# A change to a kernel

A Trainium2 kernel in raw Bass for eight cores. Each change is traced through the code before it is run; then its result is given, and at the end why.

## The inputs

From the reference program:

~~~python
D_MODEL = 1024
BATCH = 16
SEQ = 2048
DEPTH = 1
MOBA_HEADS = 8
MOBA_HEAD_DIM = 64
MOBA_BLOCK = 256
MOBA_TOPK = 3
MOBA_Q_CHUNK = 16
MOBA_WIDTH = MOBA_HEADS * MOBA_HEAD_DIM
DIFF_HEADS = 4
DIFF_HEAD_DIM = 64
DIFF_Q_BLOCK = 128
DIFF_WIDTH = DIFF_HEADS * 2 * DIFF_HEAD_DIM
N_BRANCHES = 2
IN_COLS = 3 * MOBA_WIDTH + 3 * DIFF_WIDTH + N_BRANCHES * D_MODEL
D_FF = -(-8 * D_MODEL // (3 * 256)) * 256
NORM_EPS = 1e-6
SUBLN_EPS = 1e-5
ALIBI_MAX_BIAS = 8.0
NEG = -1e30
def setup_inputs(seed: int = 0) -> dict:
    key = jax.random.key(seed)
    ks = jax.random.split(key, 17)
    L, D = DEPTH, D_MODEL
    def normal(k, shape, scale):
        return jax.random.normal(k, shape, dtype=jnp.float32) * scale
    def gain(k, n):
        return 1.0 + normal(k, (L, n), 0.05)
    return {
        'x': normal(ks[0], (BATCH, SEQ, D), 1.0),
        'norm_mix_pre_g': gain(ks[1], D),
        'w_in': normal(ks[2], (L, D, IN_COLS), D ** -0.5),
        'w_branch_a': normal(ks[3], (L, MOBA_WIDTH, D), MOBA_WIDTH ** -0.5),
        'w_branch_b': normal(ks[4], (L, DIFF_WIDTH, D), DIFF_WIDTH ** -0.5),
        'lam_q1': normal(ks[5], (L, DIFF_HEAD_DIM), 0.1),
        'lam_k1': normal(ks[6], (L, DIFF_HEAD_DIM), 0.1),
        'lam_q2': normal(ks[7], (L, DIFF_HEAD_DIM), 0.1),
        'lam_k2': normal(ks[8], (L, DIFF_HEAD_DIM), 0.1),
        'diff_subln_g': gain(ks[9], 2 * DIFF_HEAD_DIM),
        'w_out': normal(ks[10], (L, D, D), D ** -0.5),
        'norm_mix_post_g': gain(ks[11], D),
        'norm_ffn_pre_g': gain(ks[12], D),
        'w_gate': normal(ks[13], (L, D, D_FF), D ** -0.5),
        'w_up': normal(ks[14], (L, D, D_FF), D ** -0.5),
        'w_down': normal(ks[15], (L, D_FF, D), D_FF ** -0.5),
        'norm_ffn_post_g': gain(ks[16], D),
    }
~~~

## The kernel

This version passes the check below. Parts that the changes do not touch are left out, as marked.

~~~python
import numpy as np
import ml_dtypes
import concourse.bass as bass
import concourse.mybir as mybir
from concourse.bass_utils import run_bass_kernel_spmd
F32 = mybir.dt.float32
BF16 = mybir.dt.bfloat16
AF = mybir.ActivationFunctionType
ALU = mybir.AluOpType
AX = mybir.AxisListType
T = 2048
D = 1024
# ... lines 13 to 17 left out
MBANK = ((0, 1, 5, 2), (3, 4, 6, 7))
# ... lines 19 to 25 left out
    def alloc(self, name, shape, dtype):
        nbytes = 2 if dtype == BF16 else 4
        sz = nbytes
        for s in shape[1:]:
            sz *= s
        off = self.ptr
        self.ptr = (off + sz + 31) // 32 * 32
        assert self.ptr <= self.top, ("SBUF overflow", name, self.ptr, self.top)
        self.n += 1
        return self.nc.alloc_sbuf_tensor_at("%s_%d" % (name, self.n), list(shape), dtype, offset=off)
    def mark(self):
        return self.ptr
    def reset(self, m):
        self.ptr = m
# ... lines 40 to 50 left out
    hi = (256 * (pos // 256)).astype(np.float32)
    lo = (pos % 256).astype(np.float32)
# ... lines 53 to 85 left out
        self.g, self.mp, self.c, self.n, self.ch = g, mp, c, n, ch
        self.first, self.last = n == 0, n == c
# ... lines 88 to 91 left out
UNITS = [u for g in range(8) for u in group_units(g)]
NU = len(UNITS)
CHUNK_END = [0] * 128
# ... lines 95 to 103 stand in the diff
    return step[:3] if step[0] in PARTS else step
def opens(step):
    return step[0] in SINGLE or (step[0] in PARTS and step[3] == 0)
def closes(step):
    return step[0] in SINGLE or (step[0] in PARTS and step[3] == PARTS[step[0]] - 1)
def proj(kind, g, c):
    return [(kind, g, c, p) for p in range(PARTS[kind])]
def guard(g, a, qts):
    return [("gr", g, a, qt, pc) for qt in qts for pc in range(qt // 4 + 1)]
def spread(steps, lo, hi):
    return [(lo + (hi - lo) * i / len(steps), st) for i, st in enumerate(steps)]
# ... lines 115 to 119 left out
    for half, lo, hi in ((0, 5, 13), (1, 14, 30)):
        steps = guard(0, 0, range(8 * half, 8 * half + 8))
        for i, st in enumerate(steps):
# ... lines 123 to 128 left out
class Pass:
    def __init__(self, eng, bank, prev):
        self.eng, self.bank, self.prev, self.number = eng, bank, prev, 0
def columns(n):
# ... lines 133 to 142 stand in the diff
        self.free, self.holder = {5: 0.0, 6: 0.0, 7: 0.0}, {5: None, 6: None, 7: None}
# ... lines 144 to 149 stand in the diff
        self.table[key] = Pass(eng, bank, self.holder[bank])
# ... lines 151 to 156 left out
        bank = 7
        for step in EARLY:
# ... lines 159 to 167 left out
        for half in range(2):
            self.done["rows", 0, 0, half] = 0.0
    def needs(self, step):
        kind = step[0]
        if kind == "qk":
            u = UNITS[step[1]]
            out = [("exp", step[1] - 3)] if step[1] >= 3 else []
            return out + ([("rows", u.g, u.mp, u.c // 4)] if u.n == 0 else [])
# ... lines 176 to 182 stand in the diff
                return []
            out = [("qk" if kind != "v" else "pv", 72 * (g - 1) - 1)] if g >= 2 else []
# ... lines 185 to 218 left out
        self.busy[eng] = max(self.busy[eng], t) + dur
        return self.busy[eng] + self.SEM
    def bias_rows(self, g):
        done = self.done
        if 2 <= g < 8 and ("mt", g - 1, 0, 1) in done and ("qk", 72 * (g - 1) - 1) in done:
            done["bias", g] = max(done["mt", g - 1, 0, 1], done["qk", 72 * (g - 1) - 1]) + 4.5
    def place(self, step):
        self.order.append(step)
        done, kind, t = self.done, step[0], self.start(step)
# ... lines 228 to 256 left out
        else:
            if opens(step):
                bank = min(self.free, key=lambda i: self.free[i])
                self.register(step, bank)
                self.free[bank] = 1e9
# ... lines 262 to 268 stand in the diff
                self.number(step)
                dur = {"q": 1.19, "k": 1.19, "v": 0.6, "mt": 0.27, "yt": 0.6, "gr": 0.155 + 0.00105 * width,
                       "ks": 0.3, "nt": 1.03}.get(kind, 0.69)
                end = self.after(n.eng, self.pe + self.TO_PSUM, dur)
# ... lines 273 to 279 stand in the diff
                    done["read", step[1]] = self.pe
    def queues(self):
        done = self.done
        qs = {name: [] for name in ("nx", "nt", "hs", "proj", "gate", "gr", "yt", "qk", "pv")}
        for g in range(8):
            done["wsl", g] = 0.0
        if self.first:
# ... lines 287 to 293 stand in the diff
        for g in range(8):
# ... lines 295 to 312 stand in the diff
            lag = 6.3 if is_diff(g) else 3.3
            qs["yt"] += [(at + 72 + (36 + (b + 1) * (2 * b + 3) if b < 3 else 72) + lag, ("yt", g, b)) for b in range(4)]
# ... lines 315 to 326 stand in the diff
            return late + (50 if self.busy["act"] - self.pe < self.ACT_LEAD else 5)
        if name == "gr":
            return late + (35 if self.busy["dve"] - self.pe < self.DVE_LEAD else 3.2)
        return late + 40 if name == "pv" else late + 30 if name in ("gate", "yt") else 0.88 * late + 10
    def beside(self, qs, i):
# ... lines 332 to 334 left out
        if qs["nx"]:
            r = qs["nx"][0][1][1]
            waiting = qs["nt"] and ("hn", qs["nt"][0][1][1]) in self.done
# ... lines 338 to 349 left out
    def run(self):
        qs = self.queues()
        i = 0
        while any(qs.values()) or self.later:
# ... lines 354 to 356 left out
            for name, queue in qs.items():
                if name in ("nx", "hs") or not queue:
                    continue
                at, step = queue[0]
# ... lines 361 to 388 left out
    for it in range(2 * NF):
# ... lines 390 to 410 left out
    for seq in range(nseq):
        out += [("o", seq, k) for k in range(16)]
        for half in range(2):
# ... lines 414 to 417 left out
def build(nseq=2):
    nc = bass.Bass("TRN2", target_bir_lowering=False)
    def din(name, shape, dt=F32):
        return nc.dram_tensor(name, list(shape), dt, kind="ExternalInput").ap()
# ... lines 422 to 443 left out
    w_in_r4 = w_in.rearrange("(kc p) (a n) -> p kc a n", p=128, n=128)
# ... lines 445 to 450 left out
    ar = Arena(nc, nc.sbuf_base, nc.sbuf_top)
    ps = nc.alloc_psum_tensor("ps", [128, 8, 512], F32)
# ... lines 453 to 463 left out
    TST = [ar.alloc("tst", [128, D], F32) for _ in range(2)]
# ... lines 465 to 478 left out
    REG = [ar.alloc("reg", [128, 8, T], BF16) for _ in range(2)]
# ... lines 480 to 483 left out
    wgu_mark = ar.mark()
    WGU = [ar.alloc("wgu", [128, 8, 512], BF16) for _ in range(2)]
# ... lines 486 to 491 stand in the diff
    ar.reset(work)
    QK.append([ar.alloc("qk", [128, T], BF16) for _ in range(4)])
# ... lines 494 to 504 left out
    ind = [ar.alloc("ind", [65, 512], BF16) for _ in range(4)]
# ... lines 506 to 519 left out
    WM = [ar.alloc("wm", [128, 24, 128], BF16) for _ in range(2)]
# ... lines 521 to 530 left out
    SA = [ar.alloc("sa", [128, 512], F32) for _ in range(2)]
    SB_ = [ar.alloc("sb", [128, 512], F32) for _ in range(2)]
    assert ar.mark() <= merge_end
    TA = [TST[0][:, 512 * i:512 * i + 512] for i in range(2)]
    TB = [TST[1][:, 512 * i:512 * i + 512] for i in range(2)]
# ... lines 536 to 541 left out
    sem = nc.alloc_semaphore
# ... lines 543 to 554 left out
    s_rs = sem("row_scales")
# ... lines 556 to 561 stand in the diff
    s_pact = sem("passes_done_for_act")
    s_pdve = sem("passes_done_for_dve")
    s_eact = sem("passes_emptied_by_act")
    s_edve = sem("passes_emptied_by_dve")
# ... lines 566 to 569 left out
    s_qk = sem("scores")
    s_exp = sem("probabilities")
    s_pv = sem("weighted_sums")
    s_rl = sem("sum_reciprocals")
    s_fin = sem("chunks_normalised")
# ... lines 575 to 579 left out
    s_yt = sem("last_y_transposed")
    s_ytc = sem("last_y_copied")
    s_wm = [sem("merge_weights_%d" % i) for i in range(2)]
    s_wo = sem("w_out_loaded")
    s_mm = sem("merge_gate_products")
    s_mb = sem("merge_branch_products")
    s_sg = sem("merge_gates")
    s_mt = sem("merged_steps")
# ... lines 588 to 612 left out
    def rows_loaded(e, what, seq, k):
        rows, sem_, value = rows_landed(what, seq, k)
# ... lines 615 to 617 left out
        what, seq, k = LOADS[i]
# ... lines 619 to 630 left out
        half, r = divmod(n - 16, 52)
# ... lines 632 to 634 left out
    def emptied(e, seq, key):
        e.wait_ge(*emptying(seq, key))
    def emptying(seq, key):
        n = PLAN[seq].table[key]
        return (s_eact if n.eng == "act" else s_edve), BASE[seq][n.eng] + n.number
    def made(e, seq, key):
        e.wait_ge(*making(seq, key))
    def making(seq, key):
        n = PLAN[seq].table[key]
        return (s_pact if n.eng == "act" else s_pdve), BASE[seq][n.eng] + n.number
    def down_read(e, seq, t):
        e.wait_ge(s_pt, 3 * (16 * (seq - 1) + t) + 2)
    def transposed(e, sems, seq, k):
        e.wait_ge(sems, 16 * (seq - 1) + k + 1)
    def accumulators(ch):
        return ps[:, 3 + ch % 2, :].rearrange("p (t d) -> p t d", t=2)
    def program_pe(e):
# ... lines 652 to 660 left out
        def y_transposes(seq, g, b, bank):
            psb = ps[:, bank, :].bitcast(BF16)
            for t in range(4):
                ins = e.transpose(out=psb[:, t * 128:(t + 1) * 128], in_=YG[g % 2][:, 4 * b + t, :], identity=ident[:])
                if t == 0 and is_diff(g):
                    ins._wait_ge(s_dy, 32 * seq + 8 * (g // 2) + 2 * b + 2)
                elif t == 0:
                    ins._wait_ge(s_fin, 128 * seq + 16 * g + 8 + 2 * b + 2)
            return ins
# ... lines 670 to 680 left out
        def scores(seq, what):
# ... lines 682 to 689 left out
            for j, (col, q0, nq) in enumerate(u.parts):
# ... lines 691 to 693 left out
                if us >= 3 and j == 0:
                    ins._wait_ge(s_exp, us - 2)
                if u.last:
                    ins = e.matmul(ps[:, sb, col:col + 128], lhsT=ident[:], rhs=negtri[:], start=False, stop=True)
            ins.then_inc(s_qk, 1)
        def weighted_sum(seq, what):
# ... lines 700 to 703 left out
            acc = accumulators(u.ch)
            v0, w = (0, 129) if is_diff(u.g) else ((0, 65), (65, 65))[u.mp]
# ... lines 706 to 714 stand in the diff
                e.wait_ge(s_fin, chs - 1)
            begun = not u.first
            for j, (col, q0, nq) in enumerate(u.parts):
                for t in range(q0 // 128, 2):
# ... lines 719 to 722 left out
                    if j == 0 and t == 0:
                        ins._wait_ge(s_exp, us + 1)
                    begun = True
            ins.then_inc(s_pv, 1)
        def attention_pass(seq, step):
            kind, g = step[0], step[1]
            hT = REG[seq % 2]
# ... lines 730 to 732 left out
            free = None
            if opens(step) and n.prev:
                free = emptying(seq, n.prev)
# ... lines 736 to 739 left out
            if kind in ("q", "k"):
                _, _, c, part = step
                if part == 0:
                    if g == 0 and seq == 0:
                        emptied(e, 0, ("nt", 4 * c + 3))
                    elif g == 0:
                        transposed(e, s_trc, seq, 4 * c + 3)
                    if kind == "q" and c == 0:
                        e.wait_ge(s_wsl[p], 48 * (4 * seq + g // 2 + 1))
                w0 = 0 if kind == "q" else 128
                for kc in (2 * part, 2 * part + 1):
                    ins = e.matmul(ps[:, bank, :], lhsT=w[:, kc, w0:w0 + 128], rhs=hT[:, kc, c * 512:(c + 1) * 512],
# ... lines 752 to 757 stand in the diff
                tt = 4 * c + i
                for kc in range(4 * (part % 2), 4 * (part % 2) + 4):
                    ins = e.matmul(ps[:, bank, i * 128:(i + 1) * 128], lhsT=hT[:, kc, tt * 128:(tt + 1) * 128],
                                   rhs=w[:, kc, 256:384], start=(kc == 0), stop=(kc == 7))
                    if part == 0 and kc == 0 and free:
                        ins._wait_ge(*free)
            elif kind == "ks":
                e.wait_ge(s_wsl[p], 48 * (4 * seq + g // 2 + 1))
                e.wait_ge(s_hs, 10 * (seq + 1))
                for kc in range(8):
                    for h in range(2):
                        ins = e.matmul(ps[:, bank, 0:8], lhsT=w[:, kc, 128:256], rhs=hsx[:, h, kc, :],
                                       start=(kc == 0 and h == 0), stop=(kc == 7 and h == 1))
                        if kc == 0 and h == 0 and free:
                            ins._wait_ge(*free)
# ... lines 773 to 779 stand in the diff
                if a == 0 and c == 2:
                    e.wait_ge(s_qkx[p], 64 * (4 * seq + g // 2 + 1))
                if a == 0:
                    emptied(e, seq, ("q", g, c))
                ins = e.matmul(ps[0:72, bank, :], lhsT=diffw[a][:, :], rhs=QK[p][a][0:72, c * 512:(c + 1) * 512],
                               start=True, stop=True)
                if free:
                    ins._wait_ge(*free)
            elif kind == "gm":
                _, _, a, c = step
                if free:
                    e.wait_ge(*free)
                for hh in range(2):
                    cs = slice(hh * 256, (hh + 1) * 256)
# ... lines 794 to 818 left out
            elif kind == "yt":
                if free:
                    e.wait_ge(*free)
                ins = y_transposes(seq, g, step[2], bank)
            elif kind == "nt":
                if free:
                    e.wait_ge(*free)
                ins = norm_transposes(seq, step[1], bank)
            else:
                _, _, a, hf = step
# ... lines 829 to 835 stand in the diff
            if closes(step):
                ins.then_inc(s_pact if n.eng == "act" else s_pdve, 1)
        e.wait_ge(s_ident, 16)
        for seq in range(nseq):
            hT, yT = REG[seq % 2], REG[1 - seq % 2]
            for step in PLAN[seq].order:
                if step[0] == "qk":
                    scores(seq, step[1])
                elif step[0] == "pv":
# ... lines 845 to 883 stand in the diff
            h2T = hT
            for k in range(16):
                for hf in range(2):
                    for kc in range(8):
# ... lines 888 to 891 left out
                        elif hf == 0 and kc == 0:
                            ins._wait_ge(s_mt, 96 * seq + (93 if k == 0 else 96))
# ... lines 894 to 897 left out
            for entry in FFN[seq]:
# ... lines 899 to 909 left out
                elif kind == "gu":
# ... lines 911 to 919 left out
                    cs = slice(half * 1024 + c2 * 512, half * 1024 + (c2 + 1) * 512)
# ... lines 921 to 948 left out
        ins = e.activation(out=junk[:], in_=src, func=AF.Square, accum_out=ss[:, 0:1])
        ins._wait_ge(s_source, value)
        ins.then_inc(s_done, 1)
        ins = e.activation(out=ss[:, 1:2], in_=ss[:, 0:1], func=AF.Ln, scale=1.0 / D, bias=epsD[:, 0:1])
        ins._wait_ge(s_done, 3 * k + 1)
        ins.then_inc(s_done, 1)
        ins = e.activation(out=ss[:, 1:2], in_=ss[:, 1:2], func=AF.Exp, scale=-0.5)
        ins._wait_ge(s_done, 3 * k + 2)
        ins.then_inc(s_done, 1)
    def program_act(e):
# ... lines 959 to 1009 left out
        for seq in range(nseq):
            for step in PLAN[seq].order:
# ... lines 1012 to 1025 left out
                elif kind == "fb":
                    ch = step[1]
# ... lines 1028 to 1031 left out
                    for t in range(2):
                        ins = e.activation(out=dSQ[:, t, :], in_=dY[:, 2 * c + t, :], func=AF.Square,
                                           accum_out=dSS[f % 2][:, t:t + 1])
                        if t == 0:
                            ins._wait_ge(s_fin, 128 * seq + ch + 1)
                        ins.then_inc(s_dq, 1)
                    ins = e.activation(out=dRS[f % 4][:], in_=dSS[f % 2][:], func=AF.Ln, scale=1.0 / 128,
                                       bias=epsS[:, 0:1])
                    ins._wait_ge(s_dq, 2 * f + 2)
                    ins.then_inc(s_drs, 1)
                    ins = e.activation(out=dRS[f % 4][:], in_=dRS[f % 4][:], func=AF.Exp, scale=-0.5, bias=ln08[:, 0:1])
                    ins._wait_ge(s_drs, 2 * f + 1)
# ... lines 1044 to 1061 stand in the diff
                row_scale(e, ps[:, pair(k):pair(k) + 2, :].rearrange("p b n -> p (b n)"), 16 * seq + k, SSO, s_ors,
# ... lines 1063 to 1105 left out
        ins = e.tensor_tensor(out=tst[:], in0=tst[:], in1=resid, op=ALU.add)
        ins._wait_ge(s_done, 3 * k + 2)
        ins.then_inc(s_done, 1)
    def program_dve(e):
# ... lines 1110 to 1112 left out
        def first_constants():
            for sl in range(2):
                e.memset(pmax[sl][:], LOWEST).then_inc(s_vv1, 1)
                e.memset(nmax[sl][:], 0.0).then_inc(s_vv1, 1)
            e.memset(VV[0][:, :, 0:130:129], 1.0).then_inc(s_vv1, 1)
        def second_constants():
# ... lines 1119 to 1126 stand in the diff
                x_k, gain, hn = XFIRST[k], GAF, HNF[k % 2]
# ... lines 1128 to 1164 left out
        def negated_maxima(seq, step):
# ... lines 1166 to 1169 left out
            ins._wait_ge(*emptying(seq, ("gr", g, a, 8 * b + 7, 2 * b + 1)))
# ... lines 1171 to 1174 left out
            ins = e.scalar_tensor_tensor(out=nmax[a][:, b, 8:16], in0=rm, scalar=-1.0, in1=nmax[a][:, b, 0:8],
                                         op0=ALU.mult, op1=ALU.subtract)
            ins._wait_ge(s_nm, 3 * m + 2)
# ... lines 1178 to 1184 stand in the diff
            if kind == "nt":
                ins = e.tensor_copy(out=REG[0][:, :, g * 128:(g + 1) * 128],
                                    in_=ps[:, bank, :].bitcast(BF16).rearrange("p (k t) -> p k t", k=8))
                ins._wait_ge(*full)
                ins.then_inc(s_edve, 1)
            elif kind == "gr":
# ... lines 1191 to 1193 left out
                ins._wait_ge(*full)
                ins.then_inc(s_edve, 1)
            elif kind == "ks":
                e.wait_ge(*full)
                e.tensor_copy(out=ksum[0][:], in_=ps[0:64, bank, 0:8])
                e.tensor_copy(out=ksum[1][:], in_=ps[64:128, bank, 0:8]).then_inc(s_edve, 1)
                emptied(e, seq, step)
                for i in range(2):
                    e.tensor_tensor(out=diffw[i][0:64, 0:64].rearrange("p (n m) -> p n m", m=8),
# ... lines 1203 to 1208 stand in the diff
                                      scalar2=None, op0=ALU.is_gt)
                ins._wait_ge(*full)
                ins.then_inc(s_edve, 1)
            else:
# ... lines 1213 to 1216 left out
                ins._wait_ge(*full)
                ins.then_inc(s_edve, 1)
        def finish_chunk(seq, ch):
            g, mp, c = ch // 16, (ch % 16) // 8, ch % 8
            chs = 128 * seq + ch
            acc = accumulators(ch)
# ... lines 1223 to 1242 left out
            else:
# ... lines 1244 to 1249 left out
                e.wait_ge(s_fin, chs - 7)
# ... lines 1251 to 1254 left out
                e.scalar_tensor_tensor(out=dY[:, 2 * c + 1, :], in0=acc[:, 1, 1:129],
                                       scalar=rlam[c % 2][:, 1:2], in1=dY[:, 2 * c + 1, :],
                                       op0=ALU.mult, op1=ALU.add).then_inc(s_fin, 1)
# ... lines 1258 to 1264 stand in the diff
                    norm_rows(0, step[1])
                elif kind == "hs":
                    block_sum(0, step[1])
                elif kind == "lam":
                    e.wait_ge(s_lamt, 16)
                    lamtv = lamt[:].rearrange("p (a b d) -> p a b d", a=2, b=2)
                    e.tensor_tensor(out=lamp[:].rearrange("p (a d) -> p a d", a=2), in0=lamtv[:, :, 0, :],
                                    in1=lamtv[:, :, 1, :], op=ALU.mult).then_inc(s_lam, 1)
# ... lines 1273 to 1287 left out
            for step in range(32):
                j, c = divmod(step, 4)
# ... lines 1290 to 1300 stand in the diff
            e.wait_ge(s_mt, 96 * (seq + 1))
# ... lines 1302 to 1311 left out
            for entry in FFN[seq]:
# ... lines 1313 to 1319 left out
                elif kind == "es":
                    e.wait_ge(s_gu, 176 * (seq + 1))
# ... lines 1322 to 1328 stand in the diff
                    empty_pass(seq + 1, what)
# ... lines 1330 to 1352 left out
            if seq + 1 < nseq:
                e.wait_ge(s_dn, 16 * (seq + 1))
        all_end(e)
    def program_pool(e):
        def group_weights(g):
            a0 = 12 + g // 2 if is_diff(g) else g // 2
            for i3 in range(3):
                e.dma_start(out=WSL[g % 2][:, :, i3 * 128:(i3 + 1) * 128],
                            in_=w_in_r4[:, :, a0 + 4 * i3, :]).then_inc(s_wsl[g % 2], 16)
        def next_weights(seq, g):
# ... lines 1363 to 1368 stand in the diff
            e.dma_start(out=wm[:, 0:4, :], in_=w_a_r[:, :, js:js + 128]).then_inc(s_wm[j % 2], 16)
            e.dma_start(out=wm[:, 4:8, :], in_=w_b_r[:, :, js:js + 128]).then_inc(s_wm[j % 2], 16)
            e.dma_start(out=wm[:, 8:16, :], in_=w_in_r[:, :, 3072 + js:3072 + js + 128]).then_inc(s_wm[j % 2], 16)
            e.dma_start(out=wm[:, 16:24, :], in_=w_in_r[:, :, 4096 + js:4096 + js + 128]).then_inc(s_wm[j % 2], 16)
        def gate_up_weights(fp):
            w = WGU[fp % 2]
            e.dma_start(out=w[:, :, 0:256], in_=w_gate_r[:, :, 256 * fp:256 * fp + 256]).then_inc(s_wgu[fp % 2], 16)
            e.dma_start(out=w[:, :, 256:512], in_=w_up_r[:, :, 256 * fp:256 * fp + 256]).then_inc(s_wgu[fp % 2], 16)
        def diff_outputs(seq, g):
            if g >= 2:
                made(e, seq, ("yt", g - 2, 3))
            for c in range(8):
# ... lines 1381 to 1383 left out
                ins._wait_ge(s_fin, 128 * seq + 16 * g + 8 + c + 1)
                ins.then_inc(s_dg, 1)
                e.wait_ge(s_dg, f + 1)
                ins = e.tensor_tensor(out=YG[g % 2][:, 2 * c:2 * c + 2, :], in0=dYG[c % 2][:],
                                      in1=dRS[f % 4][:].unsqueeze(2).to_broadcast([128, 2, 128]), op=ALU.mult)
                ins._wait_ge(s_drs, 2 * f + 2)
                ins.then_inc(s_dy, 1)
        group_weights(0)
        e.wait_ge(s_hn, 8)
# ... lines 1393 to 1398 stand in the diff
            next_weights(seq, 3)
# ... lines 1400 to 1406 left out
                e.dma_start(out=woT[:, 4 * hf:4 * hf + 4, :], in_=w_out_r[:, 4 * hf:4 * hf + 4, :]).then_inc(s_wo, 16)
# ... lines 1408 to 1419 stand in the diff
                for fp in range(NFP):
# ... lines 1421 to 1425 left out
                                    in_=w_down_r[:, 2 * fp:2 * fp + 2, :]).then_inc(s_wd, 16)
            if seq + 1 < nseq:
                e.wait_ge(s_hn, 16 * (seq + 2))
                e.wait_ge(s_tr, 16 * (seq + 1))
                group_weights(0)
        all_end(e)
    def program_sp(e):
        def bias_rows(seq, g):
            hA, hB = (8 + g // 2, 8 + g // 2) if is_diff(g) else (g - 1, g)
            q = QK[g % 2]
            if g >= 2:
                e.wait_ge(s_qk, seq * NU + 72 * (g - 1))
# ... lines 1438 to 1457 left out
            e.dma_start(out=XIN[i % 3][:], in_=src[seq, k * 128:(k + 1) * 128, :]).then_inc(s_x[i % 3], 16)
# ... lines 1459 to 1469 stand in the diff
            e.wait_ge(s_dn, 16 * seq)
# ... lines 1471 to 1557 left out
~~~

## The check

Each version is built for the chip and then run in the instruction-level simulator with its race detector on. The run must end, and the outputs must be finite and agree with the reference within bounds. A version can fail by a data race, a semaphore race, a deadlock, NaN or inf, wrong values, a read of memory that it has not written, or a refusal by the build. The simulator fills memory that was never written with NaN and refuses most reads of bytes that still belong to an earlier tile. The race detector takes semaphore waits and drains, with what follows from them, as order. Queue order serves between TensorE's matmuls and transposes, except in the row-tile case below; on another engine it does not order a compute instruction's write after an earlier compute instruction's read, whatever the distance. It also counts as data races, when nothing orders them, two engines on one PSUM bank and 32-partition quadrant, reads included; two matmuls from different row tiles of one tiling mode into one bank and quadrant; and two Pool instructions in which different Q7 cores both read or both write the same 16 partitions, the cores being counted from each operand's start partition. A wait on an engine's compute instruction covers its earlier compute instructions. Most reads of SBUF or PSUM bytes last written under another tensor's name are refused, padding included.

## Change 1, to the kernel above

~~~diff
--- before.py
+++ after.py
@@ -95,9 +95,18 @@
 for _i, _u in enumerate(UNITS):
     CHUNK_END[_u.ch] = _i + 1
 AHEAD = 2
-PARTS = {"q": 4, "k": 4, "v": 8}
+PARTS = {"q": 4, "k": 4, "v": 8, "ge": 4}
 SINGLE = ("ks", "gi", "gm", "gr", "mt", "yt", "nt")
-EMPTIED_BY_DVE = ("ks", "gi", "gm", "gr", "nt")
+EMPTIED_BY_DVE = ("ks", "gi", "gm", "gr", "nt", "ge")
+EARLY_GATES = 5
+GATE_ORDER = [0, 1, 2, 5, 3, 6, 4] + list(range(7, 32))
+GATE_PLACE = {step: i for i, step in enumerate(GATE_ORDER)}
+def merge_order():
+    out = [("gate", 5), ("branch", 0), ("y", 0), ("gate", 6)] + [("branch", k) for k in range(1, 6)]
+    for k in range(7, 32):
+        out += [("gate", k), ("branch", k - 1)]
+    return out + [("branch", 31)]
+MERGE_ORDER = merge_order()
 def is_pass(step):
     return step[0] in PARTS or step[0] in SINGLE
 def pass_key(step):
@@ -133,10 +142,13 @@
     return 0.0035 + 0.000416 * n
 class Schedule:
     SEM, TO_PSUM = 0.10, 0.27
-    ACT_LEAD, DVE_LEAD, READY = 0.31, 1.14, 0.02
-    PROJ_EARLY, OTHER_EARLY = 11.06, 29.0
+    PLACES = {True: (0.31, 1.14, 0.02, 11.06, 29.0, 0.5, 29.85, 66.71, 36.0, 72.1, 11.0, 35.5, 37.3, 41.8),
+              False: (0.31, 1.14, 0.02, 11.06, 29.0, 0.5, 29.85, 66.71, 36.0, 72.1, 11.0, 35.5, 37.3, 41.8)}
     def __init__(self, first):
         self.first = first
+        (self.ACT_LEAD, self.DVE_LEAD, self.READY, self.PROJ_EARLY, self.OTHER_EARLY, self.QK_FROM, self.QK_TO, self.V_TO,
+         guard_a, guard_b, self.GUARD_HALF, self.GUARD_SPAN, mask_a, mask_b) = self.PLACES[first]
+        self.GUARD_FROM, self.MASK_LAG = (guard_a, guard_b), (mask_a, mask_b)
         self.order, self.table, self.count = [], {}, {"act": 0, "dve": 0}
         self.pe, self.busy = 0.0, {"act": 0.0, "dve": 0.0, "pool": 0.0}
         self.done = {("nm", -1, 0, 0): 0.0}
@@ -144,6 +156,9 @@
         self.later = []
         if not first:
             self.take_early()
+            self.busy["act"], self.busy["dve"], self.free[5] = 2.0, 5.1, 3.5
+            done = self.done
+            done["acc", 0], done["acc", 1] = 0.0, 3.5
     def register(self, step, bank):
         key = pass_key(step)
         eng = "dve" if step[0] in EMPTIED_BY_DVE else "act"
@@ -176,7 +191,11 @@
         if kind == "pv":
             u = UNITS[step[1]]
             out = [("exp", step[1]), ("v", u.g, u.n // 2)]
+            if u.first and u.ch < 2 and not self.first:
+                out.append(("acc", u.ch))
             return out + ([("fin", u.ch - 2)] if u.first and u.ch >= 2 else [])
+        if kind == "ge":
+            return [] if step[3] else [("pv", 503)]
         if kind in PARTS:
             _, g, c, part = step
             if part:
@@ -262,7 +281,7 @@
             n = self.table[pass_key(step)]
             width = min(512, 128 * (step[3] + 1) - 512 * step[4]) if kind == "gr" else 512
             diagonal = columns(128) if kind == "gr" and step[4] == step[3] // 4 else 0
-            self.pe = t + {"q": 2 * columns(512), "k": 2 * columns(512), "v": 4 * columns(128), "ks": 0.5,
+            self.pe = t + {"ge": 2 * columns(512), "q": 2 * columns(512), "k": 2 * columns(512), "v": 4 * columns(128), "ks": 0.5,
                            "gi": columns(512), "gm": 2 * columns(256), "gr": columns(width) + diagonal,
                            "mt": columns(128), "yt": 4 * columns(128), "nt": 8 * columns(128)}[kind]
             if closes(step):
@@ -273,7 +292,7 @@
                 self.free[n.bank] = end
                 done[pass_key(step)] = self.after(n.eng, 0.0, 0.55) if kind == "ks" else end
                 if kind == "mt":
-                    done[("rows",) + step[1:]] = end + 3.6
+                    done[("rows",) + step[1:]] = end + 3.9
                     if step[2:] == (0, 1):
                         self.bias_rows(step[1] + 1)
                 if kind == "nt":
@@ -287,7 +306,7 @@
             qs["nx"] = [(-99, ("nx", r)) for r in range(16)]
             qs["nt"] = [(-99, ("nt", r)) for r in range(16)]
             qs["hs"] = [(2 * n, ("hs", n)) for n in range(8)]
-            done["wsl", 0], done["wsl", 1], done["bias", 0], done["bias", 1] = 16.0, 30.0, 28.0, 60.0
+            done["wsl", 0], done["wsl", 1], done["bias", 0], done["bias", 1] = 22.0, 60.0, 24.0, 60.0
             qs["proj"] += [(-8, st) for c in range(4) for kind in "qkv" for st in proj(kind, 0, c)]
         else:
             done["wsl", 1], done["bias", 0], done["bias", 1] = 8.0, 0.0, 4.0
@@ -295,18 +314,18 @@
             at = 72 * (g - 1)
             if g >= 1:
                 qk = [st for c in range(4) for kind in "qk" for st in proj(kind, g, c)]
-                qs["proj"] += spread(qk, at + 0.5, at + 29.85)
-                qs["proj"] += spread([st for c in range(4) for st in proj("v", g, c)], at + 29.85, at + 66.71)
+                qs["proj"] += spread(qk, at + self.QK_FROM, at + self.QK_TO)
+                qs["proj"] += spread([st for c in range(4) for st in proj("v", g, c)], at + self.QK_TO, at + self.V_TO)
             if not is_diff(g):
                 qs["gate"].append((at + 3.2, ("ks", g)))
-                for a, lag in ((0, 37.3), (1, 41.8)):
+                for a, lag in enumerate(self.MASK_LAG):
                     for i, c in enumerate((2, 3)):
                         qs["gate"] += [(at + lag + 0.9 * i, ("gi", g, a, c)), (at + lag + 2.2 + 0.9 * i, ("gm", g, a, c))]
             for a in range(2):
                 if g == 0 and a == 0 and not self.first:
                     continue
-                begin = -60 if g == 0 and a == 0 else at + 36.0 if a == 0 else at + 72.1
-                for half, lo, hi in ((0, 0.0, 11.0), (1, 11.0, 35.5)):
+                begin = -60 if g == 0 and a == 0 else at + self.GUARD_FROM[a]
+                for half, lo, hi in ((0, 0.0, self.GUARD_HALF), (1, self.GUARD_HALF, self.GUARD_SPAN)):
                     steps = guard(g, a, range(8 * half, 8 * half + 8))
                     qs["gr"] += spread(steps, begin + lo, begin + hi) if begin > -60 else [(-6, st) for st in steps]
                     qs["gr"] += [(begin + hi, ("nm", g, a, half)), (begin + hi + 1.6, ("mt", g, a, half))]
@@ -315,12 +334,15 @@
         qs["gate"].sort(key=lambda p: p[0])
         qs["yt"].sort(key=lambda p: p[0])
         qs["yt"].pop()
+        qs["ge"] = [(10 ** 6, st) for i in range(EARLY_GATES) for half in range(2) for st in proj("ge", i, half)]
         qs["qk"] = [(i - AHEAD, ("qk", i)) for i in range(NU)]
         qs["pv"] = [(i, ("pv", i)) for i in range(NU)]
         return qs
     def rank(self, name, step, late):
         if step[0] == "mt":
             return 100
+        if name == "ge":
+            return -1000
         if name == "nt":
             return 90
         if name == "qk":
@@ -486,6 +508,8 @@
     sg_mark = ar.mark()
     SG = [ar.alloc("sg", [128, 512], F32) for _ in range(2)]
     ar.reset(wgu_mark)
+    GST = [[ar.alloc("gates", [128, 512], F32) for _ in range(2)] for _ in range(EARLY_GATES)]
+    ar.reset(wgu_mark)
     QK = [[ar.alloc("qk", [128, T], BF16) for _ in range(4)]]
     assert ar.mark() == sg_mark
     VV = [ar.alloc("vv", [128, 16, 130], BF16)]
@@ -556,6 +580,7 @@
     s_hn = sem("normed_rows")
     s_tr = sem("transposed")
     s_trc = sem("transposes_copied")
+    s_ind = sem("indicator_ones")
     s_vv1 = sem("ones_beside_v")
     s_wsl = [sem("group_weights_%d" % i) for i in range(2)]
     s_qkx = [sem("bias_rows_%d" % i) for i in range(2)]
@@ -706,9 +731,9 @@
             if u.mp == 0 and u.n == u.c and u.c % 2 == 0:
                 emptied(e, seq, ("v", u.g, u.c // 2))
             if what == 0:
-                e.wait_ge(s_vv1, 12 * seq + 5)
+                e.wait_ge(s_vv1, 8 * seq + 5)
             if what == 72:
-                e.wait_ge(s_vv1, 12 * seq + 12)
+                e.wait_ge(s_vv1, 8 * seq + 8)
             if seq >= 1 and u.ch < 2 and u.first:
                 down_read(e, seq, 14 + u.ch % 2)
             if u.first and chs >= 2:
@@ -752,6 +777,16 @@
                                    start=(kc == 0), stop=(kc == 7))
                     if kc == 0 and free:
                         ins._wait_ge(*free)
+            elif kind == "ge":
+                _, i, half, part = step
+                j, c = divmod(i, 4)
+                if c == 0 and half == 0 and part == 0:
+                    e.wait_ge(s_wm[j], 64 * (4 * seq + 1))
+                for kc in (2 * part, 2 * part + 1):
+                    ins = e.matmul(ps[:, bank, :], lhsT=WM[j][:, 8 + 8 * half + kc, :],
+                                   rhs=hT[:, kc, c * 512:(c + 1) * 512], start=(kc == 0), stop=(kc == 7))
+                    if kc == 0 and free:
+                        ins._wait_ge(*free)
             elif kind == "v":
                 _, _, c, part = step
                 i = part // 2
@@ -773,7 +808,8 @@
             elif kind == "gi":
                 _, _, a, c = step
                 if g == 1 and a == 0 and c == 2:
-                    e.wait_ge(s_vv1, 12 * seq + 12)
+                    e.wait_ge(s_vv1, 8 * seq + 8)
+                    e.wait_ge(s_ind, 4 * (seq + 1))
                     e.wait_ge(s_ac, 32 * (seq + 1))
                 if c == 2:
                     e.wait_ge(s_ks, 8 * seq + 2 * (g // 2) + a + 1)
@@ -829,7 +865,7 @@
                 if free:
                     e.wait_ge(*free)
                 if g == 0 and a == 0 and hf == 0:
-                    e.wait_ge(s_vv1, 12 * seq + 5)
+                    e.wait_ge(s_vv1, 8 * seq + 5)
                 ins = e.transpose(out=ps[0:80, bank, :].bitcast(BF16)[:, 0:128], in_=nmax[a][:, hf, :],
                                   identity=ident[:])
                 ins._wait_ge(s_nm, 3 * (2 * (16 * seq + 2 * g + a) + hf + 1))
@@ -845,39 +881,36 @@
                     weighted_sum(seq, step[1])
                 elif is_pass(step):
                     attention_pass(seq, step)
-            e.wait_ge(s_exp, NU * (seq + 1))
             e.wait_ge(s_eact, BASE[seq + 1]["act"])
             e.wait_ge(s_edve, BASE[seq + 1]["dve"])
-            for step in range(33):
-                if step < 32:
-                    j, c = divmod(step, 4)
-                    i = 32 * seq + step
-                    banks = MBANK[step % 2]
-                    cs = slice(c * 512, (c + 1) * 512)
+            for kind, step in MERGE_ORDER:
+                j, c = divmod(step, 4)
+                i = 32 * seq + step
+                banks = MBANK[step % 2]
+                cs = slice(c * 512, (c + 1) * 512)
+                if kind == "y":
+                    e.wait_ge(s_fin, 128 * (seq + 1))
+                    y_transposes(seq, 7, 3, MBANK[1][0]).then_inc(s_yt, 1)
+                elif kind == "gate":
                     if c == 0:
                         e.wait_ge(s_wm[j % 2], 64 * (4 * seq + j // 2 + 1))
                     for half in range(2):
                         for kc in range(8):
                             ins = e.matmul(ps[:, banks[2 + half], :], lhsT=WM[j % 2][:, 8 + 8 * half + kc, :],
                                            rhs=hT[:, kc, cs], start=(kc == 0), stop=(kc == 7))
-                            if step >= 2 and half == 0 and kc == 0:
-                                ins._wait_ge(s_sg, 2 * (i - 1))
+                            if step >= 7 and half == 0 and kc == 0:
+                                ins._wait_ge(s_sg, 64 * seq + 2 * GATE_PLACE[step - 2] + 2)
                         ins.then_inc(s_mm, 1)
-                if step >= 1:
-                    j, c = divmod(step - 1, 4)
-                    i = 32 * seq + step - 1
-                    banks = MBANK[(step - 1) % 2]
-                    cs = slice(c * 512, (c + 1) * 512)
+                else:
+                    if step == 0:
+                        e.wait_ge(s_exp, NU * (seq + 1))
                     if step == 1:
-                        e.wait_ge(s_fin, 128 * (seq + 1))
-                        y_transposes(seq, 7, 3, MBANK[1][0]).then_inc(s_yt, 1)
-                    if step == 2:
                         e.wait_ge(s_ytc, seq + 1)
                     for half in range(2):
                         for kc in range(4):
                             ins = e.matmul(ps[:, banks[half], :], lhsT=WM[j % 2][:, 4 * half + kc, :],
                                            rhs=yT[:, 4 * half + kc, cs], start=(kc == 0), stop=(kc == 3))
-                            if step >= 3 and half == 0 and kc == 0:
+                            if step >= 2 and half == 0 and kc == 0:
                                 ins._wait_ge(s_mt, 3 * (i - 1))
                     ins.then_inc(s_mb, 1)
             e.wait_ge(s_wo, 32 * (seq + 1))
@@ -1044,18 +1077,21 @@
                     ins.then_inc(s_drs, 1)
                 elif is_pass(step):
                     empty_pass(seq, step)
-            for step in range(32):
+            for step in GATE_ORDER:
                 i = 32 * seq + step
-                banks = MBANK[step % 2]
-                if step >= 2:
-                    e.wait_ge(s_mt, 3 * (i - 1))
-                ins = e.activation(out=SA[i % 2][:], in_=ps[:, banks[2], :], func=AF.Sigmoid)
-                ins._wait_ge(s_mm, 2 * i + 1)
-                ins.then_inc(s_sg, 1)
-                ins = e.activation(out=SB_[i % 2][:], in_=ps[:, banks[3], :], func=AF.Sigmoid)
-                ins._wait_ge(s_mm, 2 * i + 2)
-                ins.then_inc(s_sg, 1)
-                if step == 0:
+                for half in range(2):
+                    if step < EARLY_GATES:
+                        raw, out = GST[step][half][:], GST[step][half]
+                        full = emptying(seq, ("ge", step, half))
+                    else:
+                        raw, out = ps[:, MBANK[step % 2][2 + half], :], (SA, SB_)[half][step % 2]
+                        full = s_mm, 2 * ((32 - EARLY_GATES) * seq + step - EARLY_GATES) + half + 1
+                    if step >= 7 and half == 0:
+                        e.wait_ge(s_mt, 3 * (i - 1))
+                    ins = e.activation(out=out[:], in_=raw, func=AF.Sigmoid)
+                    ins._wait_ge(*full)
+                    ins.then_inc(s_sg, 1)
+                if step == 5:
                     e.wait_ge(s_yt, seq + 1)
                     y_copy(seq, 7, 3, MBANK[1][0]).then_inc(s_ytc, 1)
             for k in range(16):
@@ -1119,8 +1155,6 @@
             e.memset(VV[1][:, :, 0:130:129], 1.0).then_inc(s_vv1, 1)
             for sl in range(2):
                 e.memset(diffw[sl][:], 0.0).then_inc(s_vv1, 1)
-            for i in range(4):
-                e.memset(ind[i][64:65, :], 1.0).then_inc(s_vv1, 1)
         def norm_rows(seq, k):
             kk = 16 * seq + k
             if seq == 0:
@@ -1178,7 +1212,7 @@
             ins.then_inc(s_nm, 1)
         def empty_pass(seq, step):
             n = PLAN[seq].table[pass_key(step)]
-            if n.eng != "dve":
+            if n.eng != "dve" or not closes(step):
                 return
             kind, g, bank = step[0], step[1], n.bank
             full = making(seq, pass_key(step))
@@ -1203,6 +1237,10 @@
                                     in0=ksum[i][:].unsqueeze(1).to_broadcast([64, 8, 8]),
                                     in1=ksum[i][:].unsqueeze(2).to_broadcast([64, 8, 8]),
                                     op=ALU.subtract).then_inc(s_ks, 1)
+            elif kind == "ge":
+                ins = e.tensor_copy(out=GST[g][step[2]][:], in_=ps[:, bank, :])
+                ins._wait_ge(*full)
+                ins.then_inc(s_edve, 1)
             elif kind == "gi":
                 _, _, a, c = step
                 ins = e.tensor_scalar(out=ind[2 * a + c - 2][0:64, :], in0=ps[0:64, bank, :], scalar1=0.0,
@@ -1258,7 +1296,7 @@
         first_constants()
         for seq in range(nseq):
             second_constants()
-            e.wait_ge(s_vv1, 12 * (seq + 1))
+            e.wait_ge(s_vv1, 8 * (seq + 1))
             for step in PLAN[seq].order:
                 kind = step[0]
                 if kind == "nx":
@@ -1290,11 +1328,12 @@
                 i = 32 * seq + step
                 banks = MBANK[step % 2]
                 k2 = i % 2
-                e.wait_ge(s_sg, 2 * i + 2)
-                ins = e.tensor_tensor(out=TA[k2], in0=ps[:, banks[0], :], in1=SA[k2][:], op=ALU.mult)
+                gate_a, gate_b = GST[step] if step < EARLY_GATES else (SA[k2], SB_[k2])
+                e.wait_ge(s_sg, 64 * seq + 2 * GATE_PLACE[step] + 2)
+                ins = e.tensor_tensor(out=TA[k2], in0=ps[:, banks[0], :], in1=gate_a[:], op=ALU.mult)
                 ins._wait_ge(s_mb, i + 1)
                 ins.then_inc(s_mt, 1)
-                e.tensor_tensor(out=TB[k2], in0=ps[:, banks[1], :], in1=SB_[k2][:], op=ALU.mult).then_inc(s_mt, 1)
+                e.tensor_tensor(out=TB[k2], in0=ps[:, banks[1], :], in1=gate_b[:], op=ALU.mult).then_inc(s_mt, 1)
                 ins = e.tensor_tensor(out=mT[:, j, c * 512:(c + 1) * 512], in0=TA[k2], in1=TB[k2], op=ALU.add)
                 ins._wait_ge(s_mt, 3 * i + 2)
                 ins.then_inc(s_mt, 1)
@@ -1322,7 +1361,7 @@
                     e.wait_ge(s_act, 88 * (seq + 1))
                     e.wait_ge(s_hn, 16 * (seq + 2))
                     first_constants()
-                    e.wait_ge(s_vv1, 12 * (seq + 1) + 5)
+                    e.wait_ge(s_vv1, 8 * (seq + 1) + 5)
                 elif kind == "early" and what[0] == "nm":
                     negated_maxima(seq + 1, what)
                 elif kind == "early" and is_pass(what):
@@ -1363,6 +1402,7 @@
             made(e, seq, ("v", g - 2, 3))
             if not is_diff(g):
                 made(e, seq, ("ks", g - 2))
+            e.wait_ge(s_qk, seq * NU + 72 * (g - 2) + 16)
             group_weights(g)
         def merge_weights(j):
             wm, js = WM[j % 2], 128 * j
@@ -1393,6 +1433,8 @@
         for seq in range(nseq):
             e.wait_ge(s_dn, 16 * seq)
             group_weights(1)
+            for i in range(4):
+                e.memset(ind[i][64:65, :], 1.0).then_inc(s_ind, 1)
             next_weights(seq, 2)
             e.wait_ge(s_ac, 32 * (seq + 1))
             diff_outputs(seq, 0)
@@ -1408,12 +1450,13 @@
             merge_weights(0)
             merge_weights(1)
             diff_outputs(seq, 6)
-            e.wait_ge(s_pv, seq * NU + 504)
-            gate_up_weights(0)
-            gate_up_weights(1)
             for j in range(2, 8):
                 e.wait_ge(s_mb, 32 * seq + 4 * (j - 2) + 4)
                 merge_weights(j)
+                if j == 3:
+                    e.wait_ge(s_mt, 3 * (32 * seq + EARLY_GATES))
+                    gate_up_weights(0)
+                    gate_up_weights(1)
             e.wait_ge(s_op, 16 * (seq + 1))
             for half in range(2):
                 base = 44 * (2 * seq + half)
@@ -1459,11 +1502,13 @@
         first_rows(0)
         e.dma_start(out=GAF[:], in_=g_pre.partition_broadcast(128)).then_inc(s_ga, 16)
         e.dma_start(out=ident[:], in_=c_ident).then_inc(s_ident, 16)
-        for k in range(1, 6):
+        for k in range(1, 5):
             first_rows(k)
         e.dma_start(out=negtri[:], in_=c_negtri).then_inc(s_negtri, 16)
         bias_rows(0, 0)
-        for k in range(6, 16):
+        for k in range(5, 16):
+            if k in (5, 7, 9):
+                e.wait_ge(s_wsl[0], 16 * ((k - 3) // 2))
             first_rows(k)
         e.dma_start(out=lamt[:], in_=lamv.partition_broadcast(128)).then_inc(s_lamt, 16)
         for seq in range(nseq):
~~~

### Trace

1. The diff in order.
- Constants: kind `ge` (4 parts, emptied by DVE), `EARLY_GATES = 5`, `GATE_ORDER`, `MERGE_ORDER`.
- Schedule: `PLACES`, changed start times, an `acc` need, a `ge` queue and its rank.
- SBUF: `GST`, ten [128,512] F32 tiles at `wgu_mark`.
- Semaphores: new `s_ind`; `s_vv1` goes from 12 to 8 per sequence.
- PE: a `ge` pass (WM, hT), `gi` also waits `s_ind`, merge loop reordered, `s_exp` wait moved to branch 0.
- ACT: sigmoids in `GATE_ORDER`, in place on GST for steps 0-4.
- DVE: `ind` memsets removed, PSUM-to-GST copy added, merge products read GST or SA/SB_.
- Pool: `next_weights` waits `s_qk`, `ind` row memsets, WGU load moved behind `s_mt`.
- SP: `first_rows` order altered, with waits on `s_wsl[0]` at k = 5, 7, 9.

2. `s_vv1` count. `first_constants` gives 2 x 2 + 1 = 5. `second_constants` now gives VV[1] 1 + diffw 2 = 3. The total is 8, the early refill reaches 8(seq+1)+5, and the next sequence ends at 16. All the rewritten waits match.

3. Is `ind` row 64 safe on Pool? It is a memset of one SBUF partition, legal there. At sequence 1 it follows `e.wait_ge(s_dn, 16 * seq)`, the same value that DVE waits for before its constants. The first `gi` of group 1 waits `s_ind` 4(seq+1) and later ones follow on PE. DVE writes only partitions 0-63 of the tile. Pool's other printed compute writes go to other tensors. What shares these bytes in the FFN stands in left-out lines; the printed wait is the one used before.

4. GST bytes. WGU is 2 x 8192 = 16384 and QK[0] is 4 x 4096 = 16384, so `sg_mark` is `wgu_mark` + 16384. GST takes 20480: all of QK[0] and the first 4096 of VV[0]'s 4160. Does anything still use them when DVE copies? The first part of each `ge` pass needs `("pv", 503)`, the last unit of group 6. Group 7 uses parity 1. Group 6's scores, and its guard products that feed `rows`, precede that unit on PE. The DVE copy waits `making(...)` on the closing matmul, and matmuls complete in order by the Trainium skill's TensorE page. No old read is left.

5. GST's end. Pool loads WGU at j = 3 after `s_mt` 3(32seq+5), that is, after products 0-4 have read GST. SG and the next sequence's VV[0] constants come later still. Each GST tile is written whole by DVE, read and rewritten by ACT after `emptying(seq, ("ge", step, half))`, and read by DVE under the same name. This closes.

6. The `ge` pass itself. Key `("ge", i, half)` matches `pass_key`. Parts 0-3 cover kc 0-7, start at kc 0 and stop at kc 7. Only part 0 takes the `free` wait. DVE now returns on parts that do not close, so it copies once per pass. The WM waits occur at i = 0 and i = 4 with 64(4seq+1), so gates 5-7 inherit WM[1]. The waits ahead of `merge_weights(0)` are in left-out lines; no printed line makes them depend on a `ge`.

7. Merge banks. Gate 5 uses banks 6 and 7 after all passes are emptied. Branch 0 uses 0 and 1 after `s_exp`; the last `pv` had already waited for that count. `y` uses bank 3 after `s_fin`, gate 6 uses 5 and 2, and branch 1 uses 3 and 4 after `s_ytc`. Branch 0 reads the first column chunk of yT, whose copies belong to emptied passes; only `("yt", 7, 3)` was popped.

8. Merge counts. Places are 0,1,2 for steps 0,1,2; 3 for step 5; 4 for 3; 5 for 6; 6 for 4; 7 for 7. Gate 7 waits `s_sg` 64seq+8, step 5's second sigmoid; gate 8 waits 12, step 6's. `s_mm` is 54 per sequence: step 5 waits 54seq+1 and +2, step 31 waits 54seq+53 and +54. ACT step 7 waits products 0-5, whose branch 5 precedes gate 7. Slots SA[1], SA[0], SA[1] for 5, 6, 7 are protected. The last trip, gate 31 then branches 30 and 31, closes likewise.

9. Can the merge hang? ACT after step 5 waits `s_yt`; PE reaches `y` after gate 5 and branch 0, which need nothing from that point of ACT. Pool at j = 2 needs branch 3, gate 8 needs that load, and j = 3 needs branch 7, after gate 8. `s_mt` 15 needs branches 0-4. No cycle appears.

10. The new `next_weights` wait. For g = 2 it asks for 16 scores of group 0, for g = 7 for 360 + 16. Group g's projections start only after unit 72(g-1)-1. PE reaches these scores without the weights being loaded.

11. The SP waits: `if k in (5, 7, 9): e.wait_ge(s_wsl[0], 16 * ((k - 3) // 2))`. The values are 16, 32 and 48. Who increments? `group_weights(0)` issues three DMAs back to back, each `.then_inc(s_wsl[g % 2], 16)` on the same semaphore, with no wait between them. Value 48 means all three. Value 16 can be made of increments of the first, second and third DMA in any mixture, and likewise 32. The Trainium skill's DMA page says that each engine posts its own +1 when its data lands, and that with two DMAs in flight on one semaphore later completions fill an earlier count; DMAs on one queue are not ordered.

12. Does something else order those increments with the wait? Between the three `dma_start` calls Pool waits for nothing, and SP's earlier rows concern other semaphores. PE's printed waits on this semaphore use multiples of 48. So 16 and 32 are intermediate waits that different increments can meet. No data depends on them, since `first_rows` writes XIN and not WSL; they are pacing only. That keeps values right but does not remove the ambiguity, which stands on every schedule of sequence 0.

13. Weighing. Gate staging, merge order, aliases and counts close on printed lines. The remaining fault is the pair of partial waits on `s_wsl[0]`, met early in the run. The forecast is a semaphore race. The doubt is whether the detector takes the three DMAs of one Pool queue as ordered. If it does, a pass is likely, with the GST copy over QK[0] and VV[0] as the riskiest access, closed by the `("pv", 503)` need and the pass semaphore.

Verdict before the run: it fails with a semaphore race (chance of passing: 38 in 100).

### Result

The version failed with a semaphore race.

~~~text
SemaphoreRace: SP (I-182) waits for semaphore $135 group_weights_0 >= 16, which can be met by Pool (I-808) (incremented it to 16) and also by Pool (I-810) (incremented it to 48): on hardware the wait may pass after either.
~~~

## Trying a fix

Step 11 found it: SP (I-182) is the `first_rows` wait at k = 5, semaphore $135 is `s_wsl[0]`, and Pool (I-808) and (I-810) are the first and third loads of `group_weights(0)`. The k = 7 wait for 32 has the same slip; only 48 is exact.

~~~diff
--- before.py
+++ after.py
@@ -1508,6 +1508,6 @@
         bias_rows(0, 0)
         for k in range(5, 16):
-            if k in (5, 7, 9):
-                e.wait_ge(s_wsl[0], 16 * ((k - 3) // 2))
+            if k == 9:
+                e.wait_ge(s_wsl[0], 48)
             first_rows(k)
         e.dma_start(out=lamt[:], in_=lamv.partition_broadcast(128)).then_inc(s_lamt, 16)
~~~

The kept wait counts all three loads, so it can only be met once. Pool issues them first and waits for nothing from SP, so no cycle arises. The loads of group 2 on the same semaphore need `("v", 0, 3)`, hence rows that SP loads after this wait, and cannot race with it. No count or space changes. The main risk is a fault that this one hid, in the `ge` passes or in the Pool memsets of `ind`, whose neighbours stand in left-out lines. Chance of passing: 72 in 100.

The patched version failed with a data race.

~~~text
RaceCondition: Serialization hazard (Pool instruction with Q7 core 0 writing SBUF partitions 64-79 then Pool instruction with Q7 core 4 writing SBUF partitions 64-79): the earlier instruction is Pool instruction #14 and engine Pool is only synchronized with Pool instructions through #4 when the current instruction issues; two Q7 cores both reading, or both writing, the same 16 SBUF partitions at the same time can corrupt data and hang the Pool engine (seen on trn2 hardware). Make the Pool engine wait for the earlier instruction's completion before it issues the current one.
Earlier instruction:
I-817 :  PL Memset out=[dt.bfloat16@ind_91_133_set+32768:[[512, 1], [1, 512]]] mode=Const constant=16256  update:S[indicator_ones]++1
Current instruction:
[cut]
~~~

### A second try, on top of the first

The first fault is gone and another that it hid now shows. I-817 is one of the Pool memsets of `ind[i][64:65, :]`; the message is cut before its current instruction. Cores are counted from the operand's start partition, so this memset uses core 0 on partitions 64-79, while a full 128-partition write uses core 4 there. The next Pool compute is in `diff_outputs(seq, 0)`, whose operands likely start at partition 0. Its waits on `s_ac` and `s_fin` do not cover the memsets, which the change moved from DVE. Pool has to wait for all four, `s_ind` at 4(seq+1), before that call. Only DMAs and a wait stand between, so placing it there spares `next_weights(seq, 2)`.

~~~diff
--- before.py
+++ after.py
@@ -1437,4 +1437,5 @@
                 e.memset(ind[i][64:65, :], 1.0).then_inc(s_ind, 1)
             next_weights(seq, 2)
+            e.wait_ge(s_ind, 4 * (seq + 1))
             e.wait_ge(s_ac, 32 * (seq + 1))
             diff_outputs(seq, 0)
~~~

Each sequence adds exactly four increments, all issued earlier by Pool itself, so the wait is exact and cannot hang. It orders the memsets before every later Pool compute. The memsets of sequence 1 follow `diff_outputs(0, 6)` through `s_dy`, PE's merge and the `s_dn` wait. The four memsets share core 0 among themselves. No space changes. A third fault may still hide in the gate staging or in bytes shared through left-out lines. Chance of passing: 77 in 100.

The patched version passed the check.

The run confirms the patch, which cures the Pool fault; the try's "a wait" undercounts, since `next_weights(seq, 2)` has waits of its own. Given up are the pauses at k = 5 and 7: SP now holds back only rows 9 to 15. Three semaphores, one for each load, would keep all three. The first product of `diff_outputs` stands in left-out lines, and the message is cut before its current instruction, so that this product was the second write is inferred. The patched version was not run on a chip.

## Why change 1 failed

Two rules decide the case. By the page that step 11 cites, engines post their increments as their own data lands, DMAs are not ordered among themselves, and an intermediate count does not say which transfer has landed. An increment that the wait did not count would be safe if it were ordered after the wait or after the increments that the wait counted; here neither holds. Before the change SP did not wait on `s_wsl[0]` between its first rows, and the printed PE waits on it take multiples of 48.

The second rule is in the check and in the skill's GPSIMD page: consecutive Pool instructions are not a barrier between Q7 cores. As the cores are counted from the operand's start partition, a memset of partition 64 and a write of all 128 partitions reach partitions 64-79 from different cores. Before the change DVE did these memsets, so Pool had none to order.

On a chip the partial wait may pass at another moment, but SP then only loads input rows and reads no weights; PE still waits for the full 48. By the code, only the checker objects to that wait. The Q7 hazard is real on trn2.

The trace in hindsight. The forecast was right for the first message, and steps 11 and 12 decided it. Recounted: `(k - 3) // 2` gives 1, 2, 3, so 16, 32, 48; `s_vv1` gives 5 + 3 = 8; gates on `s_mm` give 27 x 2 = 54; GST is 20480 bytes against WGU's 16384.

Two steps need mending. Step 12 says that `first_rows` writes XIN, but the printed `XIN[i % 3]` line is indexed by `i` and `seq`, the body of `first_rows` is left out, and for sequence 0 `norm_rows` reads `XFIRST[k]`; that does not change the forecast. Step 3 compared only bytes and tensors for the `ind` memsets and missed the rule on Q7 cores. The run of the first try showed that miss as a data race, so the pass that step 13 held likely if the DMAs counted as ordered would not have come either.

Step 13's doubt is settled: the detector does not order the increments of DMAs on one Pool queue. Steps 3 and 6 leaned on left-out lines. The patched version passed, so the gate staging, merge order and counts that steps 4 to 10 closed have now been run.

To carry over. When a change adds a wait for part of the count that several DMAs put on one semaphore, check that each increment it does not count is ordered after the wait, or after the increments that it counts. For DMAs in flight together with neither order, only the full count has one meaning. When it moves a memset or another compute write to Pool, count the Q7 cores from each operand's start partition. Put a wait or an explicit drain on Pool between it and any Pool instruction, before or after it, in which another core writes the 16 partitions that it writes or reads the 16 that it reads, or which shares bytes with it that either one writes, whichever the core.
